# A change to a kernel

A Trainium2 kernel in Tile for eight cores. Each change is traced through the code before it is run; then its result is given, and at the end why.

## The inputs

From the reference program:

~~~python
D_MODEL = 2048
BATCH = 1
SEQ = 512
DEPTH = 1
N_MIXERS = 3
PLE_DIM = 256
D_FF = 4 * D_MODEL
CHUNK = 64
EPS = 1e-6
GLA_HEADS = 4
GLA_DK = D_MODEL // 2 // GLA_HEADS
GLA_DV = D_MODEL // GLA_HEADS
GLA_GATE_RANK = 16
GLA_GATE_NORM = 16.0
HGRN_EXPAND = 128
HGRN_HEADS = D_MODEL // HGRN_EXPAND
HGRN_DK = HGRN_EXPAND
HGRN_DV = D_MODEL // HGRN_HEADS
SSM_EXPAND = 2
SSM_DINNER = SSM_EXPAND * D_MODEL
SSM_HEADDIM = 64
SSM_HEADS = SSM_DINNER // SSM_HEADDIM
SSM_GROUPS = 8
SSM_STATE = 128
SSM_CONV = 4
SSM_CONV_DIM = SSM_DINNER + 2 * SSM_GROUPS * SSM_STATE
N_GLA = len(range(0, DEPTH, N_MIXERS))
N_HGRN = len(range(1, DEPTH, N_MIXERS))
N_SSM = len(range(2, DEPTH, N_MIXERS))
kernel_name = 'hybrid_gla_hgrn2_mamba2_trunk'
~~~

The reference program's inputs, by name, type and shape, before any split over the cores:

~~~text
x: bfloat16 [1, 512, 2048]
p: bfloat16 [1, 1, 512, 256]
norm_mix: bfloat16 [1, 2048]
norm_mlp: bfloat16 [1, 2048]
norm_ple: bfloat16 [1, 2048]
norm_final: bfloat16 [2048]
w_up: bfloat16 [1, 2048, 8192]
w_down: bfloat16 [1, 8192, 2048]
w_ple_proj: bfloat16 [1, 256, 2048]
w_ple_gate: bfloat16 [1, 2048, 2048]
gla_w_in: bfloat16 [1, 2048, 6160]
gla_w_gk2: bfloat16 [1, 16, 1024]
gla_b_gk: bfloat16 [1, 1024]
gla_gn: bfloat16 [1, 512]
gla_w_out: bfloat16 [1, 2048, 2048]
hgrn_lb_logits: bfloat16 [1, 2048]
hgrn_w_in: bfloat16 [0, 2048, 8192]
hgrn_gn: bfloat16 [0, 128]
hgrn_w_out: bfloat16 [0, 2048, 2048]
ssm_w_in: bfloat16 [0, 2048, 10304]
ssm_conv_w: bfloat16 [0, 4, 6144]
ssm_conv_b: bfloat16 [0, 6144]
ssm_dt_bias: bfloat16 [0, 64]
ssm_a_log: bfloat16 [0, 64]
ssm_d: bfloat16 [0, 64]
ssm_norm: bfloat16 [0, 4096]
ssm_w_out: bfloat16 [0, 4096, 2048]
~~~

## The kernel

This version passes the check below. Parts that the changes do not touch are left out, as marked.

~~~python
import ml_dtypes
import numpy as np
from concourse import bass, mybir
from concourse.replica_groups import get_cc_xor_peer_info
BF = mybir.dt.bfloat16
F32 = mybir.dt.float32
I32 = mybir.dt.int32
U16 = mybir.dt.uint16
AF = mybir.ActivationFunctionType
OP = mybir.AluOpType
AX = mybir.AxisListType
G = [list(range(8))]
# ... lines 13 to 39 left out
def _run(g):
    for _ in g:
        pass
def _mix(a, b, na, nb):
    da = db = False
    while not (da and db):
        for _ in range(na):
            if not da:
                da = next(a, StopIteration) is StopIteration
        for _ in range(nb):
            if not db:
                db = next(b, StopIteration) is StopIteration
def _take(g, n):
    for _ in range(n):
        next(g, None)
def kernel(tc, ins, outs):
    nc = tc.nc
    V, S, PE, PL, SY = nc.vector, nc.scalar, nc.tensor, nc.gpsimd, nc.sync
    out = outs[0]
    pid = SY.partition_id()
    x_in = ins["x"][0]
    w_in = ins["gla_w_in"][0].rearrange("(k p) n -> p k n", p=128)
    def kview(ap):
        return ap.rearrange("(k p) n -> p k n", p=128)
    identf_d = nc.inline_tensor(np.eye(128, dtype=np.float32), name="c_identf")
# ... lines 65 to 68 left out
    with tc.sbuf_pool(name="per", bufs=1) as per, tc.psum_pool(name="ps", bufs=1) as psp:
        def psb():
            return psp.tile([128, 512], F32, name="big", tag="big", bufs=4)
        def pst(dt=BF):
            return psp.tile([128, 1024 if dt == BF else 512], dt, name="tr", tag="tr", bufs=2)
        def pss():
            return psp.tile([128, 512], F32, name="sm", tag="sm", bufs=2)
        def rsqrt_g(pool, ss, n, scale, nm, res, eps=EPS, parts=None):
            x = pool.tile([128, n], F32, name="nwx_" + nm, bufs=2)
            y = pool.tile([128, n], F32, name="nwy_" + nm, bufs=2)
            h = pool.tile([128, n], F32, name="nwh_" + nm, bufs=2)
            t = pool.tile([128, n], F32, name="nwt_" + nm, bufs=2)
            res.append(y)
            if parts is None:
                V.tensor_scalar(x[:], ss, scale, eps, OP.mult, OP.add)
            else:
                t8 = pool.tile([128, 8], F32, name="nw8_" + nm, bufs=2)
                V.scalar_tensor_tensor(t8[:], ss, scale, parts, OP.mult, OP.add, accum_out=x[:])
            yield
            V.tensor_scalar(y[:].bitcast(I32), x[:].bitcast(I32), -0.5, float(0x5F3759DF), OP.mult, OP.add)
            yield
            if n == 1:
                V.scalar_tensor_tensor(h[:], y[:], x[:], y[:], OP.mult, OP.mult)
            else:
                V.tensor_tensor(h[:], y[:], y[:], OP.mult)
                yield
                V.tensor_tensor(h[:], h[:], x[:], OP.mult)
            yield
            V.tensor_scalar(t[:], h[:], RC[3], RC[2], OP.mult, OP.add)
            yield
            V.tensor_tensor(t[:], t[:], h[:], OP.mult)
            yield
            V.scalar_tensor_tensor(t[:], t[:], RC[1], h[:], OP.add, OP.mult)
            yield
            V.scalar_tensor_tensor(y[:], t[:], RC[0], y[:], OP.add, OP.mult)
            yield
        def wait_for(late, early):
            tc.add_manual_dep(late.ins, early.ins.name, mybir.DependencyInfo(mybir.DependencyClass.Sync, mybir.DependencyReason.DATA),
                              reason="load order")
        wout = per.tile([128, 16, 256], BF, name="wout")
        wup = per.tile([128, 16, 1024], BF, name="wup")
        wple = per.tile([128, 2, 256], BF, name="wple")
        wdnA = per.tile([128, 4, 2048], BF, name="wdnA")
        og_r = per.tile([128, 16, 512], BF, name="og_r")
        hm_r = per.tile([128, 16, 512], BF, name="hm_r")
        at_r = per.tile([128, 1280], BF, name="at_r")
        ss1_r = per.tile([128, 2, 8, 2], F32, name="ss1_r")
        ss2_r = per.tile([128, 2, 8, 2], F32, name="ss2_r")
        ident = per.tile([128, 128], BF, name="ident")
        identf = per.tile([128, 128], F32, name="identf")
        eps8 = per.tile([128, 2, 8], F32, name="eps8")
        one_c = per.tile([128, 1], BF, name="one_c")
        nplc = per.tile([128, 2], F32, name="nplc")
        nv = per.tile([128, 16], F32, name="nv")
        gnh = per.tile([128, 2], F32, name="gnh")
        h1 = per.tile([128, 4, 256], F32, name="h1")
        xo = per.tile([128, 4, 256], BF, name="xo")
        r2 = per.tile([128, 2, 2], F32, name="r2")
        pleh = per.tile([128, 4, 256], F32, name="pleh")
        nfin = per.tile([128, 256], BF, name="nfin")
        nmlp = per.tile([128, 256], BF, name="nmlp")
        nple = per.tile([128, 256], BF, name="nple")
# ... lines 131 to 137 stand in the diff
        pin = p1.tile([128, 4, 256], BF, name="pin")
        wgk = p1.tile([16, 128], BF, name="wgk")
        masks = p1.tile([128, 7, 128], BF, name="masks")
        nrows = p1.tile([16, 128], BF, name="nrows")
        nrow2 = p1.tile([5, 128], BF, name="nrow2")
        ones_f = p1.tile([128, 256], F32, name="ones_f")
        nbgk = p1.tile([128, 1], F32, name="nbgk")
        ssx = p1.tile([128, 4], F32, name="ssx")
        v = p1.tile([128, 4, 256], BF, name="v")
        Rb = p1.tile([128, 512], F32, name="Rb")
        Bc = p1.tile([128, 512], F32, name="Bc")
        kT = p1.tile([128, 512], BF, name="kT")
        qT = p1.tile([128, 512], BF, name="qT")
        og = p1.tile([128, 2, 512], BF, name="og")
        atp = p1.tile([128, 1280], BF, name="atp")
        att = p1.tile([128, 1280], BF, name="att")
        p1a_cm = tc.sbuf_pool(name="p1a", bufs=1)
        p1a = p1a_cm.__enter__()
        xs = [p1a.tile([128, 2048], BF, name=f"xs{t}") if t < 2 else p1.tile([128, 2048], BF, name=f"xs{t}") for t in range(4)]
        pT = xs[2][:, 0:1024].rearrange("p (c t) -> p c t", c=2)
        wu = kview(ins["w_up"][0])
        wd = kview(ins["w_down"][0])
        wg = kview(ins["w_ple_gate"][0])
        S.dma_start(out=nrows[:], in_=ins["norm_mix"][0].rearrange("(k p) -> k p", p=128))
# ... lines 162 to 195 stand in the diff
        wz2 = p1a.tile([128, 8], BF, name="wz2")
        V.memset(wz[:], 0.0)
        V.memset(one_c[:], 1.0)
        V.memset(eps8[:, 0, :], EPS / 8)
# ... lines 200 to 205 stand in the diff
        tp0 = pst()
        PE.transpose(tp0[:, 0:16], nrows[:], ident[0:16, 0:16])
        V.tensor_copy(nv[:], tp0[:, 0:16])
        def vectors2():
            tp = pst()
            PE.transpose(tp[:, 0:5], nrow2[:], ident[0:5, 0:5])
            V.tensor_scalar(nbgk[:], tp[:, 2:3], -1.0, None, OP.mult)
            V.tensor_scalar(gnh[:], tp[:, 0:2], 0.5, None, OP.mult)
            V.tensor_copy(nplc[:], tp[:, 3:5])
        rx = []
# ... lines 216 to 262 stand in the diff
                PE.transpose(tv[0:16, u * 128:(u + 1) * 128], lr[:, u, :], ident[:])
            lrT = p1.tile([16, 256], BF, name="lrT", bufs=1)
            S.copy(lrT[:], tv[0:16, 0:256])
# ... lines 266 to 272 stand in the diff
                H = L // 2
                n = 256 // L
                Bv = Bc[:, hs].rearrange("p (n l) -> p n l", l=L)
                dv = dt_[:, i, :].rearrange("p (n l) -> p n l", l=L)
                mid = Bv[:, :, H - 1:H].to_broadcast([128, n, H])
                V.tensor_tensor(dv[:, :, 0:H], Bv[:, :, 0:H], mid, OP.subtract)
                yield
# ... lines 280 to 286 stand in the diff
            sp = p1.tile([128, 256], F32, name="sp", bufs=1)
            S.activation(sp[:], zp[:, 0:256], AF.Softplus, bias=nbgk[:], scale=-1.0)
# ... lines 289 to 294 stand in the diff
                yield
        def og_mm(h, gp):
            for j in range(2):
                yield from mm_fm(h, wog, j, gp, j * 256)
        def kq_evac(h, ps, dst, sc):
            V.scalar_tensor_tensor(dst[:, hsl(h)], ps[:, 0:256], sc, Rb[:, hsl(h)], OP.mult, OP.mult)
        og_ = {}
        def og_gt(h, gp):
            gt = p1b.tile([128, 2, 256], F32, name="gt", bufs=1)
            og_[h] = gt
            V.tensor_tensor(gt[:], gp[:].rearrange("p (j t) -> p j t", j=2), Rb[:, hsl(h)].unsqueeze(1).to_broadcast([128, 2, 256]), OP.mult)
        def og_fin(h):
            gt = og_[h]
            th = p1b.tile([128, 2, 256], F32, name="th", bufs=1)
# ... lines 309 to 319 stand in the diff
                Bv = Bc[:, hs].rearrange("p (n l) -> p n l", l=L)
                dv = dt_[:, i, :].rearrange("p (n l) -> p n l", l=L)
# ... lines 322 to 352 stand in the diff
                if m == 0:
                    V.tensor_tensor(ablk, pv, mb, OP.mult)
# ... lines 355 to 387 stand in the diff
            pp8 = pst(F32)
            PE.matmul(pp8[:, 0:128], x8[:, 0:128], x8[:, 128:256], start=True, stop=True)
            S.copy(atp[:, c0 + 256:c0 + 384], pp8[:, 0:128])
# ... lines 391 to 399 stand in the diff
                    PE.matmul(pp[:, s * 256:(s + 1) * 256], x9k[:, s * 128:(s + 1) * 128], x9q[:], start=True, stop=True)
                S.copy(atp[:, 768:1280], pp[:])
                yield
        def acs(h):
            return slice(0, 384) if h == 0 else slice(384, 1280)
        def send_att(h):
            cs = acs(h)
            for arm in tc.SwitchCoreId([mybir.EngineType.Pool], n=128):
                p = get_cc_xor_peer_info(int(arm.logical), 1)
                cc.remote_dma(at_r[:, cs], atp[:, cs], remote_sem=cc.sems[h], pid=p.peer_pid,
                              routing_id=p.peer_routing_id, dma_engine_mask=p.peer_dma_mask)
                cc.wait_inc(cc.sems[h], bin(p.peer_dma_mask).count("1"), acquire=[at_r[:, cs]])
        def att_sum(h):
            cs = acs(h)
            V.tensor_tensor(att[:, cs], atp[:, cs], at_r[:, cs], OP.add)
        sq_ = {}
        def o_mm(h):
            hs = hsl(h)
            c0 = 384 * h
            ob = p1b.tile([128, 2, 256], BF, name="ob", bufs=1)
            sq = p1b.tile([128, 2, 256], BF, name="sq", bufs=1)
            sq_[h] = sq
            op = psb()
            for j in range(2):
                js = slice(j * 128, (j + 1) * 128)
                for u in range(2):
                    tt = 2 * h + u
                    mm = [(v[:, tt, js], att[:, c0 + u * 128:c0 + u * 128 + 128])]
                    if u == 1:
# ... lines 429 to 432 left out
                    for i, (a, b_) in enumerate(mm):
                        PE.matmul(op[:, j * 256 + u * 128:j * 256 + (u + 1) * 128], a, b_, start=(i == 0), stop=(i == len(mm) - 1))
            for j in range(2):
                V.scalar_tensor_tensor(ob[:, j, :], op[:, j * 256:(j + 1) * 256], gnh[:, j:j + 1], og[:, j, hs], OP.mult, OP.mult)
            S.activation(sq[:].rearrange("p j t -> p (j t)"), op[:], AF.Square)
            inc = cc.remote_dma_broadcast_einops(
                og_r[:].rearrange("p (r c) t -> p r c t", r=8)[:, :, :, hs], ob[:], remote_sem=cc.sems[2 + h], repeat="R p c t -> S p R c t")
            cc.wait_inc(cc.sems[2 + h], inc, acquire=[og_r[:, :, hs]])
        def o_ss(h):
            sq = sq_[h]
            sp_ = pss()
            for u in range(2):
                for j in range(2):
                    PE.matmul(sp_[:, u:u + 1], sq[:, j, u * 128:(u + 1) * 128], one_c[:], start=(j == 0), stop=(j == 1))
            ssb = p1b.tile([128, 2], F32, name="ssb", bufs=2)
# ... lines 448 to 451 left out
        def rh_g(h):
            sr = per.tile([128, 4, 2], F32, name="sr", bufs=2)
            sv = ss1_r[:, h].rearrange("p (a b) c -> p a b c", b=2)
            V.tensor_tensor(sr[:], sv[:, :, 0, :], sv[:, :, 1, :], OP.add)
            rh[h] = []
            yield from rsqrt_g(per, sr[:].rearrange("p a c -> p (a c)"), 8, 1.0 / 512.0, "h", rh[h])
        hT_ = {}
        def wout_g(h):
            hT = per.tile([128, 2, 256], BF, name="hT", bufs=2)
            ssc = per.tile([128, 2], F32, name="ssc", bufs=2)
            hT_[h] = (hT, ssc)
            tp = pss()
            tpv = tp[:].bitcast(BF)
            def scaled(u, tb):
                hb = per.tile([128, 256], BF, name="hb", bufs=2)
                V.tensor_tensor(hb[:], h1[:, tb, :], nmlp[:], OP.mult)
                jk = per.tile([128, 256], BF, name="jk", bufs=1)
                S.activation(jk[:], h1[:, tb, :], AF.Square, accum_out=ssc[:, u:u + 1])
                return hb
            def turned(u, hb):
                for c in range(2):
                    PE.transpose(tpv[:, c * 256 + u * 128:c * 256 + u * 128 + 128], hb[:, c * 128:(c + 1) * 128], ident[:])
            for u in range(2):
                tb = 2 * h + u
                for hp in range(2):
                    ps = psb()
                    for w in range(2):
                        hd = 2 * hp + w
                        for k in range(4):
                            PE.matmul(ps[:, w * 256:(w + 1) * 256], og_r[:, 4 * hd + k, tb * 128:(tb + 1) * 128], wout[:, 4 * hd + k, :], start=(k == 0), stop=(k == 3))
                            yield
                    if u == 1 and hp == 1:
                        turned(0, hb)
                    for w in range(2):
                        hd = 2 * hp + w
                        V.scalar_tensor_tensor(h1[:, tb, :], ps[:, w * 256:(w + 1) * 256], rh[h][0][:, 2 * hd + u:2 * hd + u + 1],
                                               xo[:, tb, :] if hd == 0 else h1[:, tb, :], OP.mult, OP.add)
                hb = scaled(u, tb)
            yield
            turned(1, hb)
            V.tensor_copy(hT[:].rearrange("p c t -> p (c t)"), tpv[:, 0:512])
        def send_h1(h):
            hT, ssc = hT_[h]
            hs = hsl(h)
            inc = cc.remote_dma_broadcast_einops(
                hm_r[:].rearrange("p (r c) t -> p r c t", r=8)[:, :, :, hs], hT[:], remote_sem=cc.sems[6 + h], repeat="R p c t -> S p R c t")
            cc.wait_inc(cc.sems[6 + h], inc, acquire=[hm_r[:, :, hs]])
            inc = cc.remote_dma_broadcast_einops(ss2_r[:, h], ssc[:], remote_sem=cc.sems[8 + h], repeat="R p c -> S p R c")
            cc.wait_inc(cc.sems[8 + h], inc, acquire=[ss2_r[:, h]])
        def ple_all():
            for c in range(2):
                tp = pst()
                for tb in range(4):
                    PE.transpose(tp[:, tb * 128:(tb + 1) * 128], pin[:, tb, c * 128:(c + 1) * 128], ident[:])
                S.copy(pT[:, c, :], tp[:, 0:512])
        def ple_mm():
            for tb in range(4):
                pp = pss()
# ... lines 510 to 622 stand in the diff
        o_ss(1)
        p1b_cm.__exit__(None, None, None)
        p1_cm.__exit__(None, None, None)
        with tc.sbuf_pool(name="p2", bufs=1, reuse_waits="tile") as p2:
            wdnB = p2.tile([128, 4, 2048], BF, name="wdnB")
            wgate = p2.tile([128, 16, 256], BF, name="wgate")
            aT = p2.tile([128, 8, 512], BF, name="aT")
            a2a_r = [p2.tile([128, 8, 256], BF, name=f"a2a_r{t}") for t in range(4)]
            h2_r = [p2.tile([128, 16, 128], BF, name=f"h2_r{t}") for t in range(4)]
# ... lines 632 to 651 stand in the diff
            _take(w, 32)
            _take(u0, 16)
            _run(w)
            send_h1(1)
            cc_cm.__exit__(None, None, None)
            _run(u0)
            mark = S.copy(r2[:, 0, :], ss1_r[:, 0, 0, :])
            first = len(big)
            for j in range(4):
                load(wdnA[:, j, :], wd[:, j, :], 2)
            wait_for(big[first], mark)
            for j in range(4):
                load(wdnB[:, j, :], wd[:, 4 + j, :], 2)
            for j in range(2):
                load(wgate[:, 8 * j:8 * j + 8, :], wg[:, 8 * j:8 * j + 8, :], 2)
            for t in range(4):
                PL.memset(f_r[t], 0.0)
            PL.memset(ss4_r[:], 0.0)
            c2_cm = tc.collective(replica_groups=G, shared_outs=[t[:] for t in a2a_r + h2_r] + [og_r[:], ss3_r[:], ss4_r[:]], sems=21)
            c2 = c2_cm.__enter__()
            _run(up_g(1, range(4)))
            r2s = p2.tile([128, 2, 2], F32, name="r2s")
            V.tensor_reduce(r2s[:], ss2_r[:].rearrange("p h r c -> p h c r"), AX.X, OP.add)
            V.tensor_scalar(r2s[:], r2s[:], 1.0 / D, EPS, OP.mult, OP.add)
            V.reciprocal(r2[:], r2s[:])
            h2s = [p2.tile([128, 256], F32, name=f"h2_{t}") for t in range(4)]
            def down(tb):
                ts = slice(tb * 128, (tb + 1) * 128)
                rr = r2[:, tb // 2, tb % 2:tb % 2 + 1]
                ds_ = p2.tile([128, 2048], BF, name="ds_", bufs=2)
                for n in range(4):
                    dp = psb()
                    for k in range(8):
                        w = wdnA[:, k, n * 512:(n + 1) * 512] if k < 4 else wdnB[:, k - 4, n * 512:(n + 1) * 512]
                        PE.matmul(dp[:], aT[:, k, ts], w, start=(k == 0), stop=(k == 7))
                        yield
                    if n % 2:
                        S.activation(ds_[:, n * 512:(n + 1) * 512], dp[:], AF.Copy, scale=rr)
                    else:
                        V.tensor_scalar(ds_[:, n * 512:(n + 1) * 512], dp[:], rr, None, OP.mult)
                inc = c2.remote_dma_broadcast_einops(a2a_r[tb][:], ds_[:].rearrange("p (s f) -> p s f", s=8), remote_sem=c2.sems[5 * tb], rearrange="R p S f -> S p R f")
                c2.wait_inc(c2.sems[5 * tb], inc, acquire=[a2a_r[tb][:]])
            def h2_sum(tb):
                hq = pss()
                for r in range(8):
                    PE.matmul(hq[:, 0:256], ident[:], a2a_r[tb][:, r, :], start=(r == 0), stop=(r == 7))
                V.tensor_tensor(h2s[tb][:], hq[:, 0:256], h1[:, tb, :], OP.add)
                hb = p2.tile([128, 256], BF, name="hb2", bufs=2)
                V.tensor_tensor(hb[:], h2s[tb][:], nple[:], OP.mult)
                jk = p2.tile([128, 256], BF, name="jk2", bufs=2)
                ss3 = p2.tile([128, 1], F32, name="ss3", bufs=2)
                S.activation(jk[:], h2s[tb][:], AF.Square, accum_out=ss3[:])
                yield
                tp = pst()
                for c in range(2):
                    PE.transpose(tp[:, c * 128:(c + 1) * 128], hb[:, c * 128:(c + 1) * 128], ident[:])
                hg = p2.tile([128, 2, 128], BF, name="hg", bufs=2)
                V.tensor_copy(hg[:].rearrange("p c t -> p (c t)"), tp[:, 0:256])
                inc = c2.remote_dma_broadcast_einops(h2_r[tb][:].rearrange("p (r c) t -> p r c t", r=8), hg[:], remote_sem=c2.sems[5 * tb + 1], repeat="R p c t -> S p R c t")
                c2.wait_inc(c2.sems[5 * tb + 1], inc, acquire=[h2_r[tb][:]])
                inc = c2.remote_dma_broadcast_einops(ss3_r[:, tb, :].unsqueeze(2), ss3[:], remote_sem=c2.sems[5 * tb + 2], repeat="R p c -> S p R c")
                c2.wait_inc(c2.sems[5 * tb + 2], inc, acquire=[ss3_r[:, tb, :]])
            def gate_g(tb, gp):
                for i, k in enumerate([2 * r + c for c in range(2) for r in range(8)]):
                    PE.matmul(gp[:, 0:256], h2_r[tb][:, k, :], wgate[:, k, :], start=(i == 0), stop=(i == 15))
                    yield
            def h2_last(part, st={}):
                tb = 3
                if part == 0:
                    st["f"] = psb()
                    for c in range(2):
                        PE.matmul(st["f"][:, c * 128:(c + 1) * 128], h1[:, tb, c * 128:(c + 1) * 128], identf[:], start=True, stop=False)
                        for r in range(8):
                            PE.matmul(st["f"][:, c * 128:(c + 1) * 128], a2a_r[tb][:, r, c * 128:(c + 1) * 128], ident[:], start=False, stop=(r == 7))
                    hg = [p2.tile([128, 128], BF, name=f"hgl{c}") for c in range(2)]
                    sqf = p2.tile([128, 256], BF, name="sqf")
                    st["sq"] = sqf
                    V.tensor_scalar(hg[0][:], st["f"][:, 0:128], nplc[:, 0:1], None, OP.mult)
                    S.activation(hg[1][:], st["f"][:, 128:256], AF.Copy, scale=nplc[:, 1:2])
# ... lines 731 to 736 left out
                else:
# ... lines 738 to 745 left out
                    inc = c2.remote_dma_broadcast_einops(ss3_r[:, tb, :].unsqueeze(2), ss3[:], remote_sem=c2.sems[5 * tb + 2], repeat="R p c -> S p R c")
# ... lines 747 to 832 left out
~~~

## The check

Each version is built for the chip and then run in the instruction-level simulator with its race detector on. The run must end, and the outputs must be finite and agree with the reference within bounds. A version can fail by a data race, a semaphore race, a deadlock, NaN or inf, wrong values, a read of memory that it has not written, or a refusal by the build. The simulator fills memory that was never written with NaN and refuses most reads of bytes that still belong to an earlier tile. Tile gives a tile its slot at its first write; tiles of one tag take their slots in the order in which the code first writes them, while other ready work may be reordered; a deadlock over slots is found when the kernel is built.

## Change 1, to the kernel above

~~~diff
--- before.py
+++ after.py
@@ -131,7 +131,8 @@
         p1_cm = tc.sbuf_pool(name="p1", bufs=1)
         p1 = p1_cm.__enter__()
         xT = p1.tile([128, 16, 512], BF, name="xT")
-        wv = p1.tile([128, 16, 272], BF, name="wv")
+        wv = p1.tile([128, 16, 256], BF, name="wv")
+        wlr = p1.tile([128, 16, 16], BF, name="wlr")
         wq = p1.tile([128, 16, 128], BF, name="wq")
         wk = p1.tile([128, 16, 128], BF, name="wk")
         wog = p1.tile([128, 16, 256], BF, name="wog")
@@ -162,34 +163,34 @@
         SY.dma_start(out=ident[:], in_=ident_d[:])
         for tb in range(2):
             SY.dma_start(out=xs[tb][:], in_=x_in[tb * 128:(tb + 1) * 128, :])
-        for j in range(2):
-            SY.dma_start(out=wv[:, 8 * j:8 * j + 8, 0:256], in_=w_in[:, 8 * j:8 * j + 8, bass.ds(pid * 256 + 2048, 256)])
-            if j == 0:
-                SY.dma_start(out=nrow2[0:2, :], in_=ins["gla_gn"][0].rearrange("(k p) -> k p", p=128))
-                SY.dma_start(out=nrow2[2:3, :], in_=ins["gla_b_gk"][:, :])
-                SY.dma_start(out=nrow2[3:5, :], in_=ins["norm_ple"][0].rearrange("(k p) -> k p", p=128))
-                SY.dma_start(out=wv[:, :, 256:272], in_=w_in[:, :, 6144:6160])
-                SY.dma_start(out=identf[:], in_=identf_d[:])
-                SY.dma_start(out=wgk[:], in_=ins["gla_w_gk2"][0])
+        SY.dma_start(out=wlr[:], in_=w_in[:, :, 6144:6160])
+        SY.dma_start(out=nrow2[0:2, :], in_=ins["gla_gn"][0].rearrange("(k p) -> k p", p=128))
+        SY.dma_start(out=nrow2[2:3, :], in_=ins["gla_b_gk"][:, :])
+        SY.dma_start(out=nrow2[3:5, :], in_=ins["norm_ple"][0].rearrange("(k p) -> k p", p=128))
+        SY.dma_start(out=identf[:], in_=identf_d[:])
+        SY.dma_start(out=wgk[:], in_=ins["gla_w_gk2"][0])
         SY.dma_start(out=wk[:], in_=w_in[:, :, bass.ds(pid * 128 + 1024, 128)])
         SY.dma_start(out=wq[:], in_=w_in[:, :, bass.ds(pid * 128, 128)])
-        for tb in range(2, 4):
-            SY.dma_start(out=xs[tb][:], in_=x_in[tb * 128:(tb + 1) * 128, :])
+        SY.dma_start(out=wog[:], in_=w_in[:, :, bass.ds(pid * 256 + 4096, 256)])
         SY.dma_start(out=masks[:].rearrange("p l t -> p (l t)"), in_=masks_d[:])
-        big = [SY.dma_start(out=wog[:], in_=w_in[:, :, bass.ds(pid * 256 + 4096, 256)])]
+        SY.dma_start(out=wv[:], in_=w_in[:, :, bass.ds(pid * 256 + 2048, 256)])
+        big = [SY.dma_start(out=xs[tb][:], in_=x_in[tb * 128:(tb + 1) * 128, :]) for tb in range(2, 4)]
         def load(dst, src, depth=2):
             d = SY.dma_start(out=dst, in_=src)
             if len(big) >= depth:
                 wait_for(d, big[-depth])
             big.append(d)
         for j in range(4):
-            load(wout[:, 4 * j:4 * j + 4, :], kview(ins["gla_w_out"][0])[:, 4 * j:4 * j + 4, :])
-        load(xo[:], x_in.rearrange("(b p) d -> p b d", p=128)[:, :, bass.ds(pid * 256, 256)])
-        load(nmlp[:], ins["norm_mlp"][0].unsqueeze(0).to_broadcast([128, 256]))
-        load(pin[:], ins["p"][0, 0].rearrange("(b p) d -> p b d", p=128))
-        load(wple[:], kview(ins["w_ple_proj"][0]))
-        for j in range(16):
-            load(wup[:, j, :], wu[:, j, :])
+            load(wout[:, 4 * j:4 * j + 4, :], kview(ins["gla_w_out"][0])[:, 4 * j:4 * j + 4, :], 3)
+            if j == 1:
+                load(xo[:], x_in.rearrange("(b p) d -> p b d", p=128)[:, :, bass.ds(pid * 256, 256)], 3)
+        load(nmlp[:], ins["norm_mlp"][0].unsqueeze(0).to_broadcast([128, 256]), 3)
+        for mp in range(4):
+            for j in range(4):
+                load(wup[:, 4 * j:4 * j + 4, mp * 256:(mp + 1) * 256], wu[:, 4 * j:4 * j + 4, mp * 256:(mp + 1) * 256], 3)
+            if mp == 0:
+                load(pin[:], ins["p"][0, 0].rearrange("(b p) d -> p b d", p=128), 3)
+                load(wple[:], kview(ins["w_ple_proj"][0]), 3)
         load(nple[:], ins["norm_ple"][0].unsqueeze(0).to_broadcast([128, 256]))
         load(nfin[:], ins["norm_final"][:].unsqueeze(0).to_broadcast([128, 256]))
         wz = p1a.tile([128, 512], BF, name="wz")
@@ -200,6 +201,9 @@
         V.memset(eps8[:, 1, :], EPS / 2)
         V.memset(ones_f[:], 1.0)
         S.activation(wz2[:], wz[:, 0:8], AF.Square)
+        dum = per.tile([128, 1], F32, name="dum")
+        def table(f):
+            S.activation(dum[:], eps8[:, 0, 0:1], f)
         wps = psb()
         for i in range(8):
             PE.matmul(wps[:], wz[:, 0:128], wz[:], start=True, stop=True)
@@ -216,47 +220,56 @@
         rps_ = {}
         def hsl(h):
             return slice(256 * h, 256 * h + 256)
-        def xt_group(tb, o, on_act):
+        def xt_group(tb, o, na, tp, fill=None):
             ts = slice(tb * 128, (tb + 1) * 128)
-            tp = pst()
             for kk in range(8):
                 PE.transpose(tp[:, kk * 128:(kk + 1) * 128], xs[tb][:, (8 * o + kk) * 128:(8 * o + kk + 1) * 128], ident[:])
-            if on_act:
-                for kk in range(8):
-                    S.activation(xT[:, 8 * o + kk, ts], tp[:, kk * 128:kk * 128 + 128], AF.Copy, scale=nv[:, 8 * o + kk:8 * o + kk + 1])
+            for kk in range(na):
+                S.activation(xT[:, 8 * o + kk, ts], tp[:, kk * 128:kk * 128 + 128], AF.Copy, scale=nv[:, 8 * o + kk:8 * o + kk + 1])
+            if fill is None:
+                V.tensor_tensor(xT[:, 8 * o + na:8 * o + 8, ts], tp[:, na * 128:].rearrange("p (k t) -> p k t", t=128),
+                                nv[:, 8 * o + na:8 * o + 8].unsqueeze(2).to_broadcast([128, 8 - na, 128]), OP.mult)
             else:
-                V.tensor_tensor(xT[:, 8 * o:8 * o + 8, ts], tp[:].rearrange("p (k t) -> p k t", k=8),
-                                nv[:, 8 * o:8 * o + 8].unsqueeze(2).to_broadcast([128, 8, 128]), OP.mult)
+                for kk in range(na, 8):
+                    V.tensor_scalar(xT[:, 8 * o + kk, ts], tp[:, kk * 128:kk * 128 + 128], nv[:, 8 * o + kk:8 * o + kk + 1], None, OP.mult)
+                    next(fill, None)
+                _run(fill)
+        def psbt():
+            return psb()[:].bitcast(BF)
         def xsq(tb):
             S.activation(wdnA[:, 0, :], xs[tb][:], AF.Square, accum_out=ssx[:, tb:tb + 1])
         def rx_g(h):
             return rsqrt_g(p1, ssx[:, 2 * h:2 * h + 2], 2, 1.0 / D, "x", rx)
         vps = {}
+        def lr_mm(h):
+            lp = pss()
+            for u in range(2):
+                for k in range(16):
+                    PE.matmul(lp[:, u * 16:(u + 1) * 16], xT[:, k, hsl(h)][:, u * 128:u * 128 + 128], wlr[:, k, :], start=(k == 0), stop=(k == 15))
+            return lp
         def v_mm(h):
-            hs = hsl(h)
-            vps[h] = [psb() for _ in range(2)]
-            if h == 0:
-                ku = [(8 * o + k, u) for o in range(2) for u in range(2) for k in range(8)]
-            else:
-                ku = [(8 * o + k, u) for u in range(2) for o in range(2) for k in range(8)]
-            for i, (k, u) in enumerate(ku):
-                PE.matmul(vps[h][u][:, 0:272], xT[:, k, hs][:, u * 128:u * 128 + 128], wv[:, k, :], start=(k == 0), stop=(k == 15))
-                if i % 2:
-                    yield
+            vps[h] = psb()
+            for u in range(2):
+                for k in range(16):
+                    PE.matmul(vps[h][:, u * 256:(u + 1) * 256], xT[:, k, hsl(h)][:, u * 128:u * 128 + 128], wv[:, k, :], start=(k == 0), stop=(k == 15))
+                    if k % 2:
+                        yield
         def rb(h):
             rps = pss()
             for u in range(2):
                 dg = p1.tile([128, 128], F32, name="dg", bufs=2)
-                PL.tensor_scalar(dg[:], identf[:], rx[h][:, u:u + 1], None, OP.mult)
+                V.tensor_scalar(dg[:], identf[:], rx[h][:, u:u + 1], None, OP.mult)
                 PE.matmul(rps[:, u * 128:(u + 1) * 128], ones_f[:, 0:128], dg[:], start=True, stop=True)
             S.copy(Rb[:, hsl(h)], rps[:, 0:256])
-        def v_evac(h):
-            for u in range(2):
-                S.activation(v[:, 2 * h + u, :], vps[h][u][:, 0:256], AF.Copy, scale=rx[h][:, u:u + 1])
-        def gk1(h):
+        def v_evac(h, u, on_act):
+            if on_act:
+                S.activation(v[:, 2 * h + u, :], vps[h][:, u * 256:(u + 1) * 256], AF.Copy, scale=rx[h][:, u:u + 1])
+            else:
+                V.tensor_scalar(v[:, 2 * h + u, :], vps[h][:, u * 256:(u + 1) * 256], rx[h][:, u:u + 1], None, OP.mult)
+        def gk1(h, lp):
             lr = p1.tile([128, 2, 16], BF, name="lr", bufs=2)
             for u in range(2):
-                S.activation(lr[:, u, :], vps[h][u][:, 256:272], AF.Copy, scale=rx[h][:, u:u + 1])
+                S.activation(lr[:, u, :], lp[:, u * 16:(u + 1) * 16], AF.Copy, scale=rx[h][:, u:u + 1])
             tp = pss()
             tv = tp[:].bitcast(BF)
             for u in range(2):
@@ -266,7 +279,7 @@
             return lrT
         def decay_subs0(h):
             hs = hsl(h)
-            dt_ = p1b.tile([128, 4, 256], F32, name="dt_", bufs=2)
+            dt_ = p1b.tile([128, 4, 256], F32, name="dt_", bufs=1)
             e = p1b.tile([128, 4, 256], BF, name="e", bufs=4)
             for i in range(4):
                 L = 2 << i
@@ -280,7 +293,8 @@
                 V.tensor_tensor(dv[:, :, H:L], mid, Bv[:, :, H:L], OP.subtract)
                 yield
                 E_[h, i + 1] = e[:, i, :]
-            S.activation(e[:], dt_[:], AF.Exp, scale=1.0 / 16.0)
+                if i % 2:
+                    S.activation(e[:, i - 1:i + 1, :], dt_[:, i - 1:i + 1, :], AF.Exp, scale=1.0 / 16.0)
         def gk2(h, lrT):
             zp = pss()
             PE.matmul(zp[:, 0:256], wgk[:], lrT[:], start=True, stop=True)
@@ -289,6 +303,10 @@
             return sp
         def gk3(h, sp):
             V.tensor_tensor_scan(Bc[:, hsl(h)], ones_f[:], sp[:], 0.0, OP.mult, OP.add)
+            nb = p1b.tile([128, 3], F32, name="nb", bufs=2)
+            V.tensor_scalar(nb[:, 0:2], Bc[:, 256 * h + 127:256 * h + 256:128], -1.0 / 16.0, None, OP.mult)
+            V.tensor_scalar(nb[:, 2:3], Bc[:, 256 * h + 127:256 * h + 128], 1.0 / 16.0, None, OP.mult)
+            nb_[h] = nb
         def mm_fm(h, w, j, ps, c):
             for k in range(16):
                 PE.matmul(ps[:, c:c + 256], w[:, k, j * 128:(j + 1) * 128], xT[:, k, hsl(h)], start=(k == 0), stop=(k == 15))
@@ -309,11 +327,12 @@
             S.activation(th[:], gt[:], AF.Tanh, scale=0.5)
             V.scalar_tensor_tensor(og[:, :, hsl(h)], th[:], 1.0, gt[:], OP.add, OP.mult)
         E_ = {}
+        nb_ = {}
         def decay1(h):
             hs = hsl(h)
-            dt_ = p1b.tile([128, 4, 256], F32, name="dt_", bufs=2)
+            dt_ = p1b.tile([128, 3, 256], F32, name="dtp", bufs=1)
             e = p1b.tile([128, 4, 256], BF, name="e", bufs=4)
-            for i in range(4):
+            for i in range(3):
                 L = 32 << i
                 H = L // 2
                 n = 256 // L
@@ -322,31 +341,40 @@
                 mid = Bv[:, :, H - 1:H].to_broadcast([128, n, H])
                 PL.tensor_tensor(dv[:, :, 0:H], Bv[:, :, 0:H], mid, OP.subtract)
                 PL.tensor_tensor(dv[:, :, H:L], mid, Bv[:, :, H:L], OP.subtract)
+            for i in range(4):
                 E_[h, 5 + i] = e[:, i, :]
-            S.activation(e[:], dt_[:], AF.Exp, scale=1.0 / 16.0)
-        def decay9(h):
-            hs = hsl(h)
+            nb = nb_[h]
+            B = Bc[:, hs]
+            S.activation(e[:, 0:3, :], dt_[:, 0:3, :], AF.Exp, scale=1.0 / 16.0)
+            S.activation(e[:, 3, 0:128], B[:, 0:128], AF.Exp, scale=1.0 / 16.0, bias=nb[:, 0:1])
+            S.activation(e[:, 3, 128:256], B[:, 128:256], AF.Exp, scale=-1.0 / 16.0, bias=nb[:, 2:3])
             e9 = p1b.tile([128, 256], BF, name=f"e9{h}")
             if h == 0:
-                d9 = p1b.tile([128, 256], F32, name="d9")
-                PL.tensor_tensor(d9[:], Bc[:, hs], Bc[:, 255:256].to_broadcast([128, 256]), OP.subtract)
-                S.activation(e9[:], d9[:], AF.Exp, scale=1.0 / 16.0)
+                S.activation(e9[:], B, AF.Exp, scale=1.0 / 16.0, bias=nb[:, 1:2])
             else:
-                S.activation(e9[:], Bc[:, hs], AF.Exp, scale=-1.0 / 16.0)
+                S.activation(e9[:], B, AF.Exp, scale=-1.0 / 16.0)
             E_[h, 9] = e9
+        X_ = {}
+        def halves(h, l, src, side):
+            L = 1 << l
+            H = L // 2
+            vw = [a.rearrange("p (n l) -> p n l", l=L)[:, :, side * H:(side + 1) * H] for a in (X_[h, l][:], E_[h, l], src[:, hsl(h)])]
+            return vw
+        def att_k(h):
+            for l in range(1, 9):
+                X_[h, l] = p1b.tile([128, 256], BF, name="xl", bufs=8)
+                a, b, c = halves(h, l, kT, 0)
+                PL.tensor_tensor(a, b, c, OP.mult)
+            if h == 1:
+                X_[9, 0] = p1b.tile([128, 256], BF, name="x9k")
+                PL.tensor_tensor(X_[9, 0][:], E_[0, 9][:], kT[:, 0:256], OP.mult)
         def att_g(h):
             hs = hsl(h)
             c0 = 384 * h
             ablk = atp[:, c0:c0 + 256].rearrange("p (b t) -> p b t", b=2)
-            def scaled(l):
-                L = 1 << l
-                H = L // 2
-                xl = p1b.tile([128, 256], BF, name="xl", bufs=4)
-                xv = xl[:].rearrange("p (n l) -> p n l", l=L)
-                ev = E_[h, l].rearrange("p (n l) -> p n l", l=L)
-                PL.tensor_tensor(xv[:, :, 0:H], ev[:, :, 0:H], kT[:, hs].rearrange("p (n l) -> p n l", l=L)[:, :, 0:H], OP.mult)
-                V.tensor_tensor(xv[:, :, H:L], ev[:, :, H:L], qT[:, hs].rearrange("p (n l) -> p n l", l=L)[:, :, H:L], OP.mult)
-                return xl
+            def qs(l):
+                a, b, c = halves(h, l, qT, 1)
+                V.tensor_tensor(a, b, c, OP.mult)
             def keep(pp, m):
                 pv = pp[:, 0:256].rearrange("p (b t) -> p b t", b=2)
                 mb = masks[:, m:m + 1, :].to_broadcast([128, 2, 128])
@@ -355,33 +383,26 @@
                 else:
                     V.copy_predicated(ablk, mb.bitcast(U16), pv)
             pend = None
-            for l in range(0, 5):
-                if l == 0:
-                    lt, rt, off = kT, qT, 256 * h
-                else:
-                    lt = rt = scaled(l)
-                    off = 0
+            for l in range(0, 6):
+                lt, rt, off = (kT, qT, 256 * h) if l == 0 else (X_[h, l], X_[h, l], 0)
                 pp = pst(F32)
                 for b in range(2):
                     o_ = off + b * 128
                     PE.matmul(pp[:, b * 128:(b + 1) * 128], lt[:, o_:o_ + 128], rt[:, o_:o_ + 128], start=True, stop=True)
+                if l == 0:
+                    qs(1)
+                qs(l + 2)
                 if pend:
                     keep(*pend)
                 pend = (pp, l)
                 yield
-            x5, x6 = scaled(5), scaled(6)
-            pp = pst(F32)
-            for b in range(2):
-                PE.matmul(pp[:, b * 128:(b + 1) * 128], x5[:, b * 128:(b + 1) * 128], x5[:, b * 128:(b + 1) * 128], start=True, stop=True)
-            keep(*pend)
-            yield
-            x7 = scaled(7)
+            x6, x7, x8 = (X_[h, l] for l in (6, 7, 8))
             for b in range(2):
                 for q in range(2):
                     o_ = b * 128 + q * 64
                     PE.matmul(pp[64 * q:64 * q + 32, o_ + 32:o_ + 64], x6[:, o_:o_ + 32], x6[:, o_ + 32:o_ + 64], start=True, stop=True)
-            yield
-            x8 = scaled(8)
+            qs(8)
+            yield
             for b in range(2):
                 o_ = b * 128
                 PE.matmul(pp[0:64, o_ + 64:o_ + 128], x7[:, o_:o_ + 64], x7[:, o_ + 64:o_ + 128], start=True, stop=True)
@@ -391,9 +412,8 @@
             keep(pp, 5)
             yield
             if h == 1:
-                x9k = p1b.tile([128, 256], BF, name="x9k")
+                x9k = X_[9, 0]
                 x9q = p1b.tile([128, 256], BF, name="x9q")
-                PL.tensor_tensor(x9k[:], E_[0, 9][:], kT[:, 0:256], OP.mult)
                 V.tensor_tensor(x9q[:], E_[1, 9][:], qT[:, 256:512], OP.mult)
                 pp = pst(F32)
                 for s in range(2):
@@ -510,113 +530,107 @@
                 for c in range(2):
                     PE.matmul(pp[:, 0:256], pT[:, c, tb * 128:(tb + 1) * 128], wple[:, c, :], start=(c == 0), stop=(c == 1))
                 S.activation(pleh[:, tb, :], pp[:, 0:256], AF.Copy, scale=0.5)
+        def up_g(h, mps):
+            hs = hsl(h)
+            for mp in mps:
+                up = psb()
+                for u in range(2):
+                    m = 2 * mp + u
+                    for k in range(16):
+                        PE.matmul(up[:, u * 256:(u + 1) * 256], wup[:, k, m * 128:(m + 1) * 128], hm_r[:, k, hs], start=(k == 0), stop=(k == 15))
+                        yield
+                p2, aT = late
+                rl = p2.tile([128, 512], F32, name="rl", bufs=2)
+                S.activation(rl[:], up[:], AF.Relu)
+                V.tensor_tensor(aT[:, 2 * mp:2 * mp + 2, hs], rl[:].rearrange("p (u t) -> p u t", u=2), up[:].rearrange("p (u t) -> p u t", u=2), OP.mult)
+        late = []
         cc_cm = tc.collective(replica_groups=G, shared_outs=[og_r[:], hm_r[:], ss1_r[:], ss2_r[:], at_r[:]], sems=10)
         cc = cc_cm.__enter__()
         xsq(0)
         xsq(1)
-        xt_group(0, 0, False)
-        xt_group(0, 1, False)
-        xt_group(1, 0, False)
-        xt_group(1, 1, True)
+        xt_group(0, 0, 0, pst())
+        xt_group(0, 1, 0, pst())
+        xt_group(1, 0, 0, psbt())
+        xt_group(1, 1, 4, psbt(), rx_g(0))
+        table(AF.Softplus)
         vectors2()
         p1a_cm.__exit__(None, None, None)
         p1b_cm = tc.sbuf_pool(name="p1b", bufs=1, reuse_waits="tile")
         p1b = p1b_cm.__enter__()
-        vm = v_mm(0)
-        _run(vm)
-        _run(rx_g(0))
-        kp, qp = psb(), psb()
-        g = mm_fm(0, wk, 0, kp, 0)
-        _take(g, 3)
-        lrT = gk1(0)
-        _take(g, 5)
-        sp = gk2(0, lrT)
-        rb(0)
-        v_evac(0)
-        _run(g)
-        gk3(0, sp)
-        kq_evac(0, kp, kT, 1.0)
+        def gates(h, kp, k):
+            lp = lr_mm(h)
+            _take(k, 3)
+            lrT = gk1(h, lp)
+            _take(k, 5)
+            sp = gk2(h, lrT)
+            rb(h)
+            table(AF.Exp)
+            _run(k)
+            gk3(h, sp)
+            kq_evac(h, kp, kT, 1.0)
+        kp = psb()
+        gates(0, kp, mm_fm(0, wk, 0, kp, 0))
         _run(decay_subs0(0))
-        _run(mm_fm(0, wq, 0, qp, 0))
-        kq_evac(0, qp, qT, 1.0 / 16.0)
         decay1(0)
-        decay9(0)
-        xsq(2)
-        xsq(3)
-        xt_group(2, 0, False)
-        xt_group(2, 1, False)
-        vm = v_mm(1)
-        _take(vm, 4)
-        xt_group(3, 0, False)
-        _take(vm, 4)
-        xt_group(3, 1, False)
+        att_k(0)
+        _run(mm_fm(0, wq, 0, kp, 256))
+        kq_evac(0, kp[:, 256:512], qT, 1.0 / 16.0)
         gp = psb()
         go = og_mm(0, gp)
-        _take(go, 6)
-        _take(vm, 4)
-        _run(rx_g(1))
         at = att_g(0)
-        _take(at, 1)
-        _take(go, 4)
-        _take(vm, 4)
-        lrT = gk1(1)
-        _take(at, 1)
-        _take(go, 4)
-        sp = gk2(1, lrT)
-        rb(1)
-        _take(at, 1)
-        _take(go, 6)
-        v_evac(1)
-        _take(at, 1)
-        _take(go, 6)
-        _take(at, 1)
+        for _ in range(8):
+            _take(at, 1)
+            _take(go, 4)
+        _run(at)
         _run(go)
-        kp = psb()
-        g = mm_fm(1, wk, 0, kp, 0)
+        send_att(0)
         og_gt(0, gp)
-        _take(at, 1)
-        _take(g, 4)
-        gk3(1, sp)
-        _take(at, 1)
-        _take(g, 4)
-        _run(at)
         og_fin(0)
-        send_att(0)
-        decay1(1)
-        _run(decay_subs0(1))
-        decay9(1)
-        _run(g)
-        kq_evac(1, kp, kT, 1.0)
-        qp = psb()
-        g = mm_fm(1, wq, 0, qp, 0)
-        _take(g, 4)
+        vm = v_mm(0)
+        xsq(2)
+        _take(vm, 8)
+        v_evac(0, 0, True)
+        xt_group(2, 0, 0, pst())
+        xt_group(2, 1, 0, pst())
+        xsq(3)
+        xt_group(3, 0, 0, psbt())
+        _run(vm)
+        v_evac(0, 1, False)
         att_sum(0)
         o_mm(0)
-        _run(g)
-        kq_evac(1, qp, qT, 1.0 / 16.0)
+        xt_group(3, 1, 4, psbt(), rx_g(1))
+        table(AF.Softplus)
         o_ss(0)
+        kp = psb()
+        gates(1, kp, mm_fm(1, wk, 0, kp, 0))
+        r = rh_g(0)
+        _mix(decay_subs0(1), r, 1, 1)
+        decay1(1)
+        att_k(1)
+        _run(mm_fm(1, wq, 0, kp, 256))
+        kq_evac(1, kp[:, 256:512], qT, 1.0 / 16.0)
+        w = wout_g(0)
+        at = att_g(1)
+        for _ in range(8):
+            _take(at, 1)
+            _take(w, 4)
+        _run(at)
+        vm = v_mm(1)
+        _take(vm, 6)
+        _run(w)
+        send_h1(0)
+        send_att(1)
+        _run(vm)
+        v_evac(1, 0, True)
+        v_evac(1, 1, True)
         gp = psb()
         go = og_mm(1, gp)
-        at = att_g(1)
-        _take(go, 4)
-        for _ in range(7):
-            _take(at, 1)
-            _take(go, 4)
+        _run(go)
         og_gt(1, gp)
-        w = wout_g(0)
-        r = rh_g(0)
-        for _ in range(3):
-            _take(at, 1)
-            _take(r, 3)
-            _take(w, 2)
-        _run(at)
-        _run(r)
         og_fin(1)
-        send_att(1)
-        _take(w, 33 - 6)
         ple_all()
-        _run(w)
-        send_h1(0)
+        u0 = up_g(0, range(4))
+        _take(u0, 30)
         att_sum(1)
         o_mm(1)
         ple_mm()
@@ -632,20 +646,8 @@
             f_r = [og_r[:, 4 * t:4 * t + 4, :].rearrange("p a (b f) -> p (a b) f", f=256) for t in range(4)]
             ss3_r = p2.tile([128, 4, 8], F32, name="ss3_r")
             ss4_r = p2.tile([128, 4, 8], F32, name="ss4_r")
-            def up_g(h, mps):
-                hs = hsl(h)
-                for mp in mps:
-                    up = psb()
-                    for u in range(2):
-                        m = 2 * mp + u
-                        for k in range(16):
-                            PE.matmul(up[:, u * 256:(u + 1) * 256], wup[:, k, m * 128:(m + 1) * 128], hm_r[:, k, hs], start=(k == 0), stop=(k == 15))
-                            yield
-                    rl = p2.tile([128, 512], F32, name="rl", bufs=2)
-                    S.activation(rl[:], up[:], AF.Relu)
-                    V.tensor_tensor(aT[:, 2 * mp:2 * mp + 2, hs], rl[:].rearrange("p (u t) -> p u t", u=2), up[:].rearrange("p (u t) -> p u t", u=2), OP.mult)
-            u0 = up_g(0, range(4))
-            _take(u0, 30)
+            late += [p2, aT]
+            _take(u0, 34)
             w = wout_g(1)
             _take(w, 1)
             _run(rh_g(1))
~~~

### Trace

1. Hunks in order.
 - `wv` shrinks to 256 columns and `wlr` [128,16,16] takes the low-rank columns.
 - Loads are reordered. `big` starts with the two `xs[2..3]` loads, depth becomes 3 for the loads from `wout` through `wple`, and `wup` comes in 16 blocks.
 - `dum` and `table` are added.
 - `xt_group` takes `na`, `tp` and `fill`; `psbt` views a "big" bank as BF. `lr_mm` is new, and `v_mm` uses one bank. `rb` moves from PL to V; `v_evac` and `gk1` get new operands.
 - `dt_` drops to one buffer, `dtp` and `nb` are new, and `d9` goes. Exp is split in halves, and level 8 and, for h=0, level 9 use bias.
 - `att_k` and `X_` (xl, 8 buffers) replace `scaled`; `att_g` loops over 6 levels.
 - `up_g` moves up and reads `late`.
 - The main order is rewritten: `kp` holds both k and q, and `wout_g(0)` runs inside `att_g(1)`.
 - `late += [p2, aT]` is followed by `_take(u0, 34)`.

2. Space, in bytes per partition padded to 32.
 - `per`: the large tiles through `at_r` come to 93696, and all remaining tiles including `dum`, `hT`, `hb` and `jk` bring it to 110752.
 - `p1`: xT 16384, weights 25088, xs[2..3] 8192, and the rest brings it to 73664.
 - `p1b`: dt_ 4096, dtp 3072, e 8192, nb 64, e9 1024, xl 4096, x9 1024, gt and th 4096, ob and sq 2048, ssb 64, giving 27776.
 - The sum is 212192 against 208 KiB = 212992, so 800 remain. The old dt_ + xl + d9 = 8192+2048+1024 equals the new 4096+4096+3072, so growth is only `nb` 64 and `dum` 32. `p1a` (9248) is smaller than `p1b`. The Trainium skill's SBUF page gives 208 KiB only as approximate. The sum fits that figure.

3. Loads. Does every reader have a writer? `wlr` is filled whole, and `wv[:]` is one load of 256 columns. The `wup` blocks 4j..4j+4 × mp*256 cover 16×1024 once. `load` with depth 3 on a list of 2 adds no wait; the third entry then makes the next load wait on `big[-3]`, an earlier DMA. All edges point backward.

4. `xt_group`.
 - With `na=0` and no fill, one V op covers `tp[:, 0:]`, 8×128 columns. A `psb` bank is 512 F32 = 1024 BF, so `psbt` holds exactly 8 transposes.
 - With `na=4`, ACT writes kk 0..3 and V writes 4..7, drawing four steps of `rx_g`; `_run(fill)` finishes it. `res.append(y)` runs at the first `next`, so `rx[0]` and then `rx[1]` exist. `ssx[:, 0:2]` is written by `xsq(0)` and `xsq(1)`, and `ssx[:, 2:4]` by `xsq(2)` and `xsq(3)`, all ahead of their generators. ACT and V on one bank are ordered by the tile dependencies.

5. `gates(0)`. `lp`, `tv`'s tile, `zp` and `rps` rotate over two "sm" banks. `lp` has its last read in `gk1` before `zp` is written, and `tv` is read by `S.copy(lrT...)` before `rps`. In `lr_mm` the group u=1 starts after u=0 stopped, so clearing bits loses nothing. `kp` is the same: `_run(k)` ends columns 0:256 before the q group starts at 256. The start flag clears bits, not data, so a delayed `kq_evac` would still see k; same-bank tracking also orders PE and V.

6. `v_mm(0)`: 8 yields per u, so `_take(vm, 8)` emits exactly the sixteen matmuls of u=0. `v_evac(0, 0, True)` then reads a finished half. `v_evac(0, 1, False)` follows `_run(vm)`. For h=1 the take of 6 is followed by `_run(vm)` before both evacuations.

7. Is the biased exponent equal to the removed subtraction? `Bc[:, 256*h+127:256*h+256:128]` picks 127 and 255 (383 and 511 for h=1). nb0 = -B127/16, nb1 = -B255/16, nb2 = +B127/16. The first half gives exp((B-B127)/16), the second exp((B127-B)/16); e9 for h=0 gives exp((B-B255)/16). All three match the old `dt_` formulas with H=128. `gk3(h)` writes `nb` before `decay1(h)` reads it. A per-partition bias is legal for ACTIVATE on the skill's ScalarE page.

8. E tiles. `decay_subs0` fires Exp at i=1 on slices 0:2 and at i=3 on 2:4, each after its subtractions. `decay1` writes `dtp` 0..2 with PL, then e 0..2 from it and e 3 from B. "e" has four tiles for four calls, so no slot is awaited. "dt_" and "dtp" at one buffer wait for h=0's Exp, long since emitted.

9. `att_k` and `att_g`. PL writes side 0 of X1..X8 and V writes side 1 through `qs`. At l=0 come `qs(1)` and `qs(2)`; at l=3, `qs(5)`; at l=5, `qs(7)`; afterwards `qs(8)`. Matmul l therefore finds `qs(l)` emitted at least one iteration earlier. x6 was completed at l=4, x7 at l=5, and x8 before the x8 matmuls that remain. No half stays unwritten.
 - Is `keep` right at the end? At l=5 `keep(*pend)` handles level 4, and pp of level 5 then receives x6, x7 and x8 blocks before `keep(pp, 5)`. "tr" with 2 buffers: level l+1 waits for `keep` of l-1, already emitted.
 - For h=1, eight new xl tiles wait on readers in `att_g(0)`, all emitted before. `X_[9, 0]` is written before `x9k` is read. PL touches SBUF only.

10. Big banks. Does anything hold four? `kp`, `gp`, `vps[0]`, psbt, `op`, psbt follow with evacuations close behind. In the middle, `wout_g(0)` uses one bank at a time beside the incoming `vps[1]`. Later `up` (first) sits with `op` of h=1. No first write awaits a release coming later in order.

11. Could `up_g` unpack an empty `late`? Each mp has 32 yields; `_take(u0, 30)` stops two matmuls short of `p2, aT = late`. After `late += [p2, aT]`, 34 more reach yield 64: mp 0 is evacuated and mp 1 multiplied but not evacuated. `_take(u0, 16)` evacuates mp 1, and `_run(u0)` completes the rest. One bank held plus `wout_g(1)`'s is fine.

12. Communication. `send_h1(0)` now precedes `send_att(1)` on every core alike. Semaphores keep their numbers: 0/1, 2/3, 6/7, 8/9; one incrementer each. Does PE waiting on `hm_r` in the early `up_g` block a peer's `send_h1(0)`? That send needs `wout_g(0)`, `rh_g(0)` and `ss1_r`, all earlier, so no cycle forms. `send_att(1)` does not depend on `up_g` either. The `o_ss` sending lines are left out but untouched.

13. Late inputs. `o_mm(0)` has `og` from `og_fin(0)`, `v` 0..1, and `att_sum(0)`; `o_mm(1)` has all four v blocks and `att_sum(1)`. `rh_g(0)` ends inside `_mix` before `wout_g(0)` reads `rh[0][0]`. `pT` overwrites `xs[2]` in `ple_all`, after its transposes and `xsq(2)`. `dum` is only written, from `eps8`, which was memset.

14. Weighing. No certain or possible fault came out. The riskiest new access is the early `up_g`, with `late` empty; `_take(u0, 30)` against 32 yields closes it. Second is the space margin of 800 bytes, where growth is 96. The forecast is a pass.

Verdict before the run: it passes the check (chance of passing: 84 in 100).

### Result

The version passed the check.

## Why change 1 passed

A near version was refused by the build:

~~~text
ValueError: Not enough space for pool "p1b" with 28.125 kb per partition, max_allocated=0 in MemoryType.SB. There was 27.75 kb per partition left
Pool allocated at kernel.py:661
~~~

From that version to this one:

~~~diff
--- before.py
+++ after.py
@@ -280,5 +280,5 @@
         def decay_subs0(h):
             hs = hsl(h)
-            dt_ = p1b.tile([128, 4, 256], F32, name="dt_", bufs=2)
+            dt_ = p1b.tile([128, 4, 256], F32, name="dt_", bufs=1)
             e = p1b.tile([128, 4, 256], BF, name="e", bufs=4)
             for i in range(4):
@@ -331,5 +331,5 @@
         def decay1(h):
             hs = hsl(h)
-            dt_ = p1b.tile([128, 4, 256], F32, name="dt_", bufs=2)
+            dt_ = p1b.tile([128, 3, 256], F32, name="dtp", bufs=1)
             e = p1b.tile([128, 4, 256], BF, name="e", bufs=4)
             for i in range(3):
~~~

The place that decided is SBUF. `p1b` gains four more `xl` slots (2048 bytes per partition) and `nb` (64), and loses `d9` (1024).

The near version kept `name="dt_", bufs=2` in both `decay_subs0` and `decay1`. One tag of two 4096-byte slots is 8192 bytes. The message asks 28.125 KiB (28800 bytes) where 27.75 KiB (28416) was left, 384 too many.

This version has `name="dt_", bufs=1` (4096) and `[128, 3, 256]` with `name="dtp", bufs=1` (3072), 7168 together. That saves 1024, so the pool needs 27776 and fits with 640 to spare. The rule comes from the message: a pool's slots must fit in what the open pools leave.

The smaller buffers stay correct. `decay1` now loops `range(3)`, and level 8 goes straight from `B` through `bias=nb[:, 0:1]` and `bias=nb[:, 2:3]`, so the dropped fourth slice has no reader. With one slot, the second `decay_subs0` waits only for the first one's Exp calls, emitted earlier, so no cycle over slots forms. The near version never ran; its values and timing are not run.

On a chip. No chip run of this version is shown, and a pass in the simulator leaves that open.

The trace in hindsight. The forecast was right. Step 2 decided it: its 27776 for `p1b` agrees with the message, 28800 less 1024. Step 2 is false in "so 800 remain": the message leaves 28416, so 640 remain. Its limit rested on an approximate 208 KiB, and step 14 repeats "space margin of 800 bytes". Step 12 is false in "one incrementer each": slots 2, 3, 6, 7, 8 and 9 are broadcasts pushed by eight senders; of the slots it lists, only 0 and 1 have one peer. Step 12 also leaned on left-out `o_ss` lines. Step 9 is false in "receives x6, x7 and x8 blocks": `x8` goes to its own bank, `pp8`, and `S.copy` carries that to `atp`; `pp` of level 5 takes only the x6 and x7 blocks before `keep(pp, 5)`. Step 7 is false in "All three match the old `dt_` formulas": the two halves of level 8 do, while `e9` replaces the removed `d9`, whose formula it matches. Step 14 ranked the early `up_g` above space; the near version broke on space. The pass settles the doubts over slots, the empty `late` and the biased Exp in the simulator.

To carry over. When a change adds buffers to a nearly full pool, sum every tag as slots times its largest tile against the space the open pools leave. When a tag is split or shrunk to fit, check that each dropped slice has lost its reader and that a reused slot's last reader is emitted earlier.
